# Two-layer modulated transformer trunk with attention, convolution and gated feed-forward blocks

A Trainium2 kernel in Tile, and a series of changes to it. Each change is traced through the code, then its result is given.

The kernel keeps the activations in `xT` and streams the projection weights from HBM through `Weights`: `load_to` fills the three `raw` slots by DMA, and `split_to` turns each piece marked for splitting into an F32R `whi` tile and a `wlo` remainder, `AHEAD` pieces before use. PE accumulates three products of high and low parts in the eight PSUM banks, and `act_split` parks the matching Vector subtraction for activations in `later` until `tick()` or `flush()` issues it. Modulation columns come from `ada()`, which multiplies a loaded weight tile by `cB` and sums it into `mod`; these tiles are requested ahead in queue order. Rotary tables `cc` and `sn` are built as range-reduced angles and then passed through `AF.Sin`. Tile places the semaphores and hands out slots by tag, while `tc.manual_schedule` names PE, DVE, Activation and Pool as the engines that keep the order of the code.

## The inputs

The reference program's inputs, by name, type and shape:

~~~text
x: float32 [1, 256, 2048]
c: float32 [1, 2048]
positions: int32 [1, 256]
ada_w: float32 [2, 2048, 12288]
ada_b: float32 [2, 12288]
norm_g: float32 [2, 2, 2048]
ffn_w_up: float32 [2, 2048, 11264]
ffn_conv_w: float32 [2, 3, 11264]
ffn_conv_b: float32 [2, 11264]
ffn_w_down: float32 [2, 5632, 2048]
ev_w_in: float32 [1, 2048, 4632]
ev_w_out: float32 [1, 2048, 2048]
ev_conv_w: float32 [1, 31, 1024]
ev_conv_b: float32 [1, 1024]
ev_conv_ln_g: float32 [1, 1024]
ev_conv_ln_b: float32 [1, 1024]
ev_q_norm: float32 [1, 128]
ev_k_norm: float32 [1, 3, 128]
ev_cmp_k_pos: float32 [1, 32, 128]
ev_cmp_k_w1: float32 [1, 4096, 256]
ev_cmp_k_w2: float32 [1, 256, 128]
ev_cmp_v_pos: float32 [1, 32, 128]
ev_cmp_v_w1: float32 [1, 4096, 256]
ev_cmp_v_w2: float32 [1, 256, 128]
od_w_in: float32 [1, 2048, 3584]
od_w_out: float32 [1, 2048, 2048]
od_q_norm: float32 [1, 128]
od_k_norm: float32 [1, 128]
od_sinks: float32 [1, 8]
od_gmlp_ln_g: float32 [1, 1024]
od_gmlp_ln_b: float32 [1, 1024]
od_gmlp_w_s: float32 [1, 8, 128, 128]
od_gmlp_b_s: float32 [1, 8, 128]
~~~

## The kernel

This version passes the check below. Parts that the changes do not touch are left out, as marked.

~~~python
from contextlib import ExitStack
import concourse.bass as bass
import concourse.tile as tile
from concourse import mybir
from concourse.masks import make_identity
from concourse._compat import with_exitstack
F32 = mybir.dt.float32
F32R = mybir.dt.float32r
I32 = mybir.dt.int32
AF = mybir.ActivationFunctionType
ALU = mybir.AluOpType
AX = mybir.AxisListType
ENG = mybir.EngineType
P = 128
D = 2048
T = 256
NT = 2
KD = D // P
FF = 5632
KF = FF // P
NQ = 4
QK = KF // NQ
FIRST = 4
HEADS = 8
NC = 15
L = 32
EPS = 1e-6
NEG = -1e30
SCALE = 128.0 ** -0.5
RAW = 2048
PIECE = 1024
TWO_PI = 6.283185307179586
C1 = 6.28125
C2 = 0.0019350051879882812
C3 = 3.0199159819572e-07
MAGIC = 12582912.0
AHEAD = 2
ADA_BUFS = 6
LOADS = 2
NSPLIT = 3
TAPS_ACT = 7
PRE = 5
LO_0 = 0.5
LO_1 = 0.3
LO_2 = 0.5
LO_3 = 0.6
LO_F = 0.6
ADA_1 = 0.25
ADA_2 = 0.25
ADA_3 = 0.3
ADA_F0U = 0.25
ADA_F0D = 0.25
ADA_L1 = 0.3
ADA_F1 = 0.2
CONV = 1.6
ADA_OUT = 0.4
LO_L1 = 0.5
class Weights:
    def __init__(self, nc, pool):
        self.nc, self.pool = nc, pool
        self.loads, self.pieces = [], []
        self.raw, self.parts = {}, {}
        self.nload = self.nsplit = self.taken = 0
        self.debt, self.share = 0.0, 0.0
    def want(self, src, nk, w, cuts=None):
        k0 = 0
        while k0 < nk:
            n = min(nk - k0, RAW // w)
            c = cuts
            if c is None:
                parts = -(-n // (PIECE // w))
                per = -(-n // parts)
                c = [min(per, n - u) * w for u in range(0, n, per)]
            self.loads.append((src[:, k0 * w:(k0 + n) * w], n * w))
            o = 0
# ... lines 76 to 79 left out
    def want_raw(self, src, n):
        self.loads.append((src, n))
        self.pieces.append((len(self.loads) - 1, 0, n, False))
    def load_to(self, i):
        while self.nload <= min(i, len(self.loads) - 1):
            src, n = self.loads[self.nload]
            raw = self.pool.tile([P, RAW], F32, tag="raw", name="raw")
            self.nc.sync.dma_start(raw[:, :n], src)
            self.raw[self.nload] = raw
            self.nload += 1
    def split_to(self, i):
        nc = self.nc
        while self.nsplit <= min(i, len(self.pieces) - 1):
            load, o, n, split = self.pieces[self.nsplit]
            self.load_to(load + LOADS)
            raw = self.raw[load][:, o:o + n]
            if split:
                hi = self.pool.tile([P, PIECE], F32R, tag="whi", name="whi", bufs=NSPLIT)
                lo = self.pool.tile([P, PIECE], F32R, tag="wlo", name="wlo", bufs=NSPLIT)
                nc.scalar.activation(hi[:, :n], raw, AF.Copy)
                self.debt += self.share * n
                eng = nc.vector
                if self.debt > 0:
# ... lines 103 to 105 left out
                self.parts[self.nsplit] = (hi, lo)
            else:
                self.parts[self.nsplit] = raw
            self.nsplit += 1
    def take(self):
        i = self.taken
        self.split_to(i + AHEAD)
        self.taken += 1
        return self.parts.pop(i), self.pieces[i][2]
@with_exitstack
def trunk(ctx, tc, a, out):
    nc = tc.nc
    V, S, G, PE = nc.vector, nc.scalar, nc.gpsimd, nc.tensor
    ctx.enter_context(tc.manual_schedule(engines={ENG.PE, ENG.DVE, ENG.Activation, ENG.Pool}))
    const = ctx.enter_context(tc.tile_pool(name="const", bufs=1))
    wp = ctx.enter_context(tc.tile_pool(name="wp", bufs=3))
    hm = ctx.enter_context(tc.tile_pool(name="hm", bufs=12))
    sm = ctx.enter_context(tc.tile_pool(name="sm", bufs=2))
    psum = ctx.enter_context(tc.tile_pool(name="psum", bufs=8, space=bass.MemoryType.PSUM))
    def bank():
        return psum.tile([P, 512], F32, tag="bank", name="bank")
    cc = const.tile([P, 3, P], F32, name="cc")
    sn = const.tile([P, 3, P], F32, name="sn")
    cB = const.tile([P, D], F32, name="cB")
    xT = const.tile([P, KD, T], F32, name="xT")
    adab = const.tile([P, 192], F32, name="adab")
    normg = const.tile([P, 4, KD], F32, name="normg")
    posi = const.tile([P, 3], I32, name="posi")
    inv = const.tile([P, 64], F32, name="inv")
    mod = const.tile([P, 2, 96], F32, name="mod")
    ident = const.tile([P, P], F32, name="ident")
    onesm = const.tile([P, P], F32, name="onesm")
    W = Weights(nc, wp)
    def want_out(src, first):
        for b in range(PRE):
            W.want(src[b, :, first * 1024:(first + 1) * 1024], 8, P)
        for b in range(PRE):
            W.want(src[b, :, (1 - first) * 1024:(2 - first) * 1024], 8, P)
        for b in range(PRE, KD):
            W.want(src[b], KD, P)
    def want_ffn(i):
        for kt in range(KD):
            W.want(a["wup1"][i, kt], 2 * FIRST, P)
        for q in range(NQ):
            for j in range(q * QK, (q + 1) * QK):
                if j >= FIRST:
                    for ab in range(2):
                        W.want(a["wup"][i, j - FIRST, ab], KD, P)
            for kt in range(KD):
                W.want(a["wdn"][i, q, kt], QK, P)
# ... lines 156 to 177 left out
        W.want(a["od_u"][c], KD, P)
    want_out(a["od_out"], 0)
    want_ffn(1)
    def both_parts(i, base):
        return [(i, base + 16 * (1 - j % 2) + j // 2) for j in range(32)]
    queue = both_parts(0, 0) + [(0, j) for j in range(32, 48)] + both_parts(0, 48) + [(0, j) for j in range(80, 96)]
    queue += both_parts(1, 0) + [(1, j) for j in range(32, 48)] + both_parts(1, 48) + [(1, j) for j in range(80, 96)]
    loaded = []
    done = set()
    source = [None, 2]
    def ada_load(n):
        while len(loaded) < n and queue:
            i, j = queue.pop(0)
            if (i, j) == (0, 32):
                source[1] = 2
            if source[1] > 2:
                w = source[0].tile([P, D], F32, tag="ada0", name="ada0", bufs=source[1])
            else:
                w = wp.tile([P, D], F32, tag="ada", name="ada", bufs=2)
            nc.sync.dma_start(w, a["adaw"][i, j])
            loaded.append((i, j, w))
    def ada():
        ada_load(1)
        if not loaded:
            return
        i, j, w = loaded.pop(0)
        m = mod[:, i, j:j + 1]
        V.scalar_tensor_tensor(w, w, 1.0, cB, op0=ALU.mult, op1=ALU.mult, accum_out=m)
        V.tensor_add(m, m, adab[:, i * 96 + j:i * 96 + j + 1])
        done.add((i, j))
        ada_load(source[1])
    def modulation(i, j):
        while (i, j) not in done:
            ada()
        return mod[:, i, j:j + 1]
    jobs = []
    later = []
    rate = {"ada": 0.0, "jobs": 0.0}
    credit = {"ada": 0.0, "jobs": 0.0}
    def tick():
        while later:
            later.pop(0)()
        credit["jobs"] = min(credit["jobs"] + rate["jobs"], 2.0)
        while jobs and credit["jobs"] >= 1:
            credit["jobs"] -= 1
            jobs.pop(0)()
        credit["ada"] += rate["ada"]
        while credit["ada"] >= 1:
            credit["ada"] -= 1
            ada()
    def flush():
        while later:
            later.pop(0)()
        while jobs:
            jobs.pop(0)()
    def act_split(dst, src):
        S.activation(dst[:, 0], src, AF.Copy)
        later.append(lambda: V.tensor_sub(dst[:, 1], src, dst[:, 0].bitcast(F32)))
    def mm_t(o, hi, lo, x, start, stop):
        PE.matmul(o, hi, x[:, 0], start=start, stop=False)
        PE.matmul(o, hi, x[:, 1], start=False, stop=False)
        PE.matmul(o, lo, x[:, 0], start=False, stop=stop)
    def mm_n(o, hi, lo, x, start, stop):
        for t in range(NT):
            ts_ = slice(t * P, (t + 1) * P)
            PE.matmul(o[t], x[:, 0, ts_], hi, start=start, stop=False)
            PE.matmul(o[t], x[:, 0, ts_], lo, start=False, stop=False)
            PE.matmul(o[t], x[:, 1, ts_], hi, start=False, stop=stop)
    def run_t(o, act, kts, start=True, stop=True):
        n = 0
        while n < len(kts):
            (hi, lo), w = W.take()
            for u in range(w // P):
                s_ = slice(u * P, (u + 1) * P)
                mm_t(o, hi[:, s_], lo[:, s_], act(kts[n]), start and n == 0, stop and n == len(kts) - 1)
                n += 1
            tick()
    def proj_t(act, nk=KD):
        o = bank()[:, :T]
        run_t(o, act, range(nk))
        return o
    def proj_n(width, act, at=None):
        o = [bank()[:, :width] for _ in range(NT)]
        kt = 0
# ... lines 262 to 272 left out
    def rsqrt(v, n, pr=P):
        t = sm.tile([P, 24], F32, tag="rst", name="rst")[:pr, :n]
        y = sm.tile([P, 24], F32, tag="rsy", name="rsy")[:pr, :n]
        ti = sm.tile([P, 24], I32, tag="rsi", name="rsi")[:pr, :n]
        V.tensor_scalar(ti, v.bitcast(I32), 1, None, op0=ALU.logical_shift_right)
        V.tensor_scalar(y.bitcast(I32), ti, -1.0, float(0x5F3759DF), op0=ALU.mult, op1=ALU.add)
        for _ in range(3):
            V.tensor_tensor(t, y, y, op=ALU.mult)
            V.scalar_tensor_tensor(t, v, -0.5, t, op0=ALU.mult, op1=ALU.mult)
            V.scalar_tensor_tensor(y, t, 1.5, y, op0=ALU.add, op1=ALU.mult)
        return y
    def broadcast(dst, col):
        dg = sm.tile([P, P], F32, tag="diag", name="diag")
        V.tensor_scalar(dg, ident, col, None, op0=ALU.mult)
        PE.matmul(dst, onesm, dg, start=True, stop=True)
    ssq = {}
    def square_in(kt):
        if kt == 0:
            ssq[0] = sm.tile([P, T], F32, tag="ssq", name="ssq", bufs=1)
            S.activation(ssq[0], xT[:, kt], AF.Square)
        else:
            s = sm.tile([P, T], F32, tag="sq", name="sq")
            S.activation(s, xT[:, kt], AF.Square)
            V.tensor_add(ssq[0], ssq[0], s)
    def token_rstd():
# ... lines 298 to 300 left out
        v = sm.tile([P, NT], F32, tag="rv", name="rv")
        V.tensor_scalar(v, pt[:, :NT], 1.0 / D, EPS, op0=ALU.mult, op1=ALU.add)
        r = rsqrt(v, NT)
        p = bank()
        for t in range(NT):
            broadcast(p[:, t * P:(t + 1) * P], r[:, t:t + 1])
        bc = sm.tile([P, T], F32, tag="bc", name="bc", bufs=1)
        V.tensor_copy(bc, p[:, :T])
        return bc
    class Modulated:
        def __init__(self, i, which):
            self.i, self.which, self.base = i, which, 48 * which
            self.tiles, self.n, self.open = [], 0, []
            self.gs = sm.tile([P, KD], F32, tag="gs", name="gs")
            self.bc = token_rstd()
        def begin(self):
# ... lines 317 to 320 left out
            V.scalar_tensor_tensor(gs, modulation(self.i, self.base + 16 + kt), 1.0,
                                   normg[:, 2 * self.i + self.which, c_], op0=ALU.add, op1=ALU.mult)
            sh = modulation(self.i, self.base + kt)
            if kt % 2 == 0:
                self.tiles.append(hm.tile([P, 2, 2, T], F32R, tag="hm", name="h"))
            h = self.tiles[-1][:, kt % 2]
            t = sm.tile([P, T], F32, tag="hn", name="hn")
            V.tensor_tensor(t, xT[:, kt], self.bc, op=ALU.mult)
            f = sm.tile([P, T], F32, tag="hf", name="hf")
            S.activation(f, t, AF.Identity, bias=sh, scale=gs)
            S.activation(h[:, 0], t, AF.Identity, bias=sh, scale=gs)
            self.open.append((h, f))
        def end(self):
            h, f = self.open.pop(0)
            V.tensor_sub(h[:, 1], f, h[:, 0].bitcast(F32))
        def __call__(self, kt):
            while self.n <= min(kt + 1, KD - 1) and self.n < KD:
                self.begin()
            while len(self.open) > self.n - 1 - kt:
                self.end()
            return self.tiles[kt // 2][:, kt % 2]
    def add_into_x(o, kt, i, gate):
        V.scalar_tensor_tensor(xT[:, kt], o, modulation(i, gate * 16 + kt), xT[:, kt], op0=ALU.mult, op1=ALU.add)
    def out_proj(i, mix, halves):
        pre = [bank()[:, :T] for _ in range(PRE)]
# ... lines 346 to 348 left out
        for b in range(KD):
            if b < PRE:
                run_t(pre[b], mix, halves[1], False, True)
                o = pre[b]
            else:
                o = proj_t(mix)
            add_into_x(o, b, i, 2)
            square_in(b)
    def head_squares(z, nh, s):
        pr = z.shape[0]
        junk = sm.tile([P, P], F32, tag="junk", name="junk", bufs=1)
        for h in range(nh):
            S.activation(junk[:pr], z[:, h], AF.Square, accum_out=s[:, h:h + 1])
    def head_scale(z, nh, r, gain, n):
        for h in range(nh):
            V.scalar_tensor_tensor(n[:, h], z[:, h], r[:, h:h + 1], gain(h), op0=ALU.mult, op1=ALU.mult)
    def rope(pool, n, nh, tab):
        pr = n.shape[0]
        w = pool.tile([P, 4, P], F32, tag="nr1", name="nrw", bufs=1)[:pr, :nh]
        G.tensor_tensor(w[:, :, :64], n[:, :, 64:], sn[:pr, tab:tab + 1, :64].to_broadcast([pr, nh, 64]), op=ALU.mult)
        G.tensor_tensor(w[:, :, 64:], n[:, :, :64], sn[:pr, tab:tab + 1, 64:].to_broadcast([pr, nh, 64]), op=ALU.mult)
        V.tensor_tensor(n, n, cc[:pr, tab:tab + 1].to_broadcast([pr, nh, P]), op=ALU.mult)
        V.tensor_tensor(n, n, w, op=ALU.add)
    def transposed(n, nh):
        p = bank()
        for j in range(nh):
            PE.transpose(p[:, j * P:(j + 1) * P], n[:, j], ident)
        return p[:, :nh * P].rearrange("p (a b) -> p a b", b=P)
    def mix_store():
        tiles = [None] * (KD // 2)
        def put(kt, f):
            if tiles[kt // 2] is None:
                tiles[kt // 2] = hm.tile([P, 2, 2, T], F32R, tag="hm", name="mix")
            act_split(tiles[kt // 2][:, kt % 2], f)
        return put, lambda kt: tiles[kt // 2][:, kt % 2]
    def ffn(i, last, up, down):
        with tc.tile_pool(name=f"ffn{i}", bufs=2) as fp:
            fcw = fp.tile([P, 88, 4], F32, name="fcw", bufs=1)
            nc.sync.dma_start(fcw, a["fcw"][:, i])
            h = Modulated(i, 1)
            W.share = LO_F
            def conv(o, blk, ab):
                w = fcw[:, blk]
                y = fp.tile([P, T], F32, tag=f"y{ab}", name="y")
                S.activation(y, o, AF.Identity, bias=w[:, 3:4], scale=w[:, 2:3])
                V.scalar_tensor_tensor(y[:, 1:], o[:, :T - 1], w[:, 1:2], y[:, 1:], op0=ALU.mult, op1=ALU.add)
                V.scalar_tensor_tensor(y[:, 2:], o[:, :T - 2], w[:, 0:1], y[:, 2:], op0=ALU.mult, op1=ALU.add)
                if ab == 0:
                    S.activation(y, y, AF.Silu)
                return y
            first = [bank()[:, :T] for _ in range(2 * FIRST)]
            rate["ada"] = 0.0
            for kt in range(KD):
                x = h(kt)
                (hi, lo), _ = W.take()
                for b in range(2 * FIRST):
                    s_ = slice(b * P, (b + 1) * P)
                    mm_t(first[b], hi[:, s_], lo[:, s_], x, kt == 0, kt == KD - 1)
                tick()
            for quarter in range(NQ):
                rate["ada"] = up
                gt = [None] * (QK // 2 + 1)
                for j in range(QK):
                    jj = quarter * QK + j
                    ys = []
                    for ab in range(2):
                        o = first[2 * jj + ab] if jj < FIRST else proj_t(h)
                        ys.append(conv(o, jj + ab * KF, ab))
                    V.tensor_tensor(ys[0], ys[0], ys[1], op=ALU.mult)
                    if j % 2 == 0:
                        gt[j // 2] = fp.tile([P, 2, 2, T], F32R, tag="g", name="g", bufs=8)
                    act_split(gt[j // 2][:, j % 2], ys[0])
                    if jj < FIRST:
                        flush()
                rate["ada"] = down
                flush()
                end = quarter == NQ - 1
                for kt in range(KD):
                    if end and kt == KD - 2:
                        rate["ada"] = 0.0
                    o = proj_t(lambda k: gt[k // 2][:, k % 2], QK)
                    add_into_x(o, kt, i, 5)
                    if end and last:
                        nc.sync.dma_start(out[:, kt], xT[:, kt])
                    elif end:
                        square_in(kt)
    start = tc.tile_pool(name="start", bufs=1)
    source[:] = [start.__enter__(), ADA_BUFS]
    crow = wp.tile([P, D], F32, tag="raw", name="crow")
    nc.sync.dma_start(crow[0:1], a["c"])
    nc.sync.dma_start(adab, a["adab"])
    for k in range(0, KD, 4):
        nc.sync.dma_start(xT[:, k:k + 4], a["xT"][:, k:k + 4])
    ada_load(2)
    W.load_to(0)
    ada_load(4)
    W.load_to(1)
    ada_load(ADA_BUFS)
    nc.sync.dma_start(normg, a["normg"])
    nc.sync.dma_start(posi, a["pos"])
    nc.sync.dma_start(inv, a["inv"].partition_broadcast(P))
    V.memset(onesm, 1.0)
    make_identity(nc, ident)
    for u in range(4):
        p = bank()
        PE.matmul(p, onesm[0:1, :], crow[0:1, u * 512:(u + 1) * 512], start=True, stop=True)
        S.activation(cB[:, u * 512:(u + 1) * 512], p, AF.Silu)
    for kt in range(KD):
        square_in(kt)
        if kt in (10, 13):
            ada()
    def tables():
        posf = sm.tile([P, 3], F32, name="posf", bufs=1)
        G.tensor_copy(posf, posi)
        st = source[0]
        ang = st.tile([P, 3, 64], F32, name="ang")
        k = st.tile([P, 3, 64], F32, name="angk")
        m = st.tile([P, 3, 64], F32, name="angm")
        for c in range(3):
            G.tensor_scalar(ang[:, c], inv, posf[:, c:c + 1], None, op0=ALU.mult)
        for shift, dst, bias in ((0.25, cc, TWO_PI / 4), (0.0, sn, 0.0)):
            r = dst[:, :, 64:]
            G.tensor_scalar(k, ang, 1.0 / TWO_PI, shift, op0=ALU.mult, op1=ALU.add)
            G.tensor_scalar(k, k, MAGIC, MAGIC, op0=ALU.add, op1=ALU.subtract)
            for n, c in enumerate((C1, C2, C3)):
                G.tensor_scalar(m, k, -c, None, op0=ALU.mult)
                G.tensor_tensor(r, m, r if n else ang, op=ALU.add)
            G.tensor_scalar(r, r, bias, 3.1415925, op0=ALU.add, op1=ALU.min)
            G.tensor_scalar(r, r, -3.1415925, None, op0=ALU.max)
    W.share = LO_0
    h = Modulated(0, 0)
    oc = [bank()[:, :T] for _ in range(2)]
    ok = [bank() for _ in range(NT)]
    oq = [[bank() for _ in range(NT)] for _ in range(2)]
    for kt in range(KD):
        x = h(kt)
        if kt == 6:
            tables()
        first, stop = kt == 0, kt == KD - 1
        (hi, lo), _ = W.take()
        for g in range(2):
            mm_t(oc[g], hi[:, g * P:(g + 1) * P], lo[:, g * P:(g + 1) * P], x, first, stop)
        mm_n(ok, hi[:, 256:768], lo[:, 256:768], x, first, stop)
        (hi, lo), _ = W.take()
        for c in range(2):
            s_ = slice(c * 512, (c + 1) * 512)
            mm_n(oq[c], hi[:, s_], lo[:, s_], x, first, stop)
    for dst in (cc, sn):
        S.activation(dst[:, :, 64:], dst[:, :, 64:], AF.Sin)
    G.tensor_copy(cc[:, :, :64], cc[:, :, 64:])
    G.tensor_scalar(sn[:, :, :64], sn[:, :, 64:], -1.0, None, op0=ALU.mult)
    start.__exit__(None, None, None)
    W.share = LO_1
    rate["ada"] = ADA_1
    put, mix = mix_store()
    with tc.tile_pool(name="l0", bufs=2) as lp:
        gains = lp.tile([P, 4, P], F32, name="gains", bufs=1)
        nc.sync.dma_start(gains.rearrange("p a b -> p (a b)"), a["gains"][:, :512].partition_broadcast(P))
        cvw = lp.tile([P, 8, 34], F32, name="cvw", bufs=1)
        nc.sync.dma_start(cvw, a["cvw"])
        pe = lp.tile([P, 2, L], F32, name="pe", bufs=1)
        nc.sync.dma_start(pe, a["cmp_pos"])
        G.tensor_scalar(cvw[:, :, :31], cvw[:, :, :31], 0.5, None, op0=ALU.mult)
        cm = lp.tile([P, 271], F32, name="cm", bufs=1)
        va = lp.tile([P, NC], F32, name="va", bufs=1)
        vm = lp.tile([P, NT, NC], F32, name="vm", bufs=1)
# ... lines 515 to 517 left out
        G.affine_select(cm[:, :256].rearrange("p (b k) -> p b k", b=2), cm[:, :256].rearrange("p (b k) -> p b k", b=2),
                        pattern=[[0, 2], [-1, P]], compare_op=ALU.is_ge, fill=NEG, base=0, channel_multiplier=1)
        for dst, t in ((cm[:, 256:], 0), (va, 1)):
            G.affine_select(dst, dst, pattern=[[-16, NC]], compare_op=ALU.is_ge, fill=NEG, base=P * t - 31,
                            channel_multiplier=1)
        G.affine_select(vm, vm, pattern=[[P, NT], [-16, NC]], compare_op=ALU.is_ge, fill=0.0, base=-31,
                        channel_multiplier=1)
        KT = lp.tile([P, 2, 527], F32, name="KT", bufs=1)
        qT = [lp.tile([P, 4, T], F32, tag="qT", name="qT") for _ in range(2)]
        def sigmoid2(dst, src):
            S.activation(dst, src, AF.Tanh, scale=0.5)
            V.tensor_scalar(dst, dst, 1.0, None, op0=ALU.add)
        def windows(kv, g, o, ab):
            z = lp.tile([P, T], F32, tag="k1", name="cmpz", bufs=4)
            S.activation(z, o, AF.Copy)
            for half in range(2):
                V.tensor_tensor(
                    ab[:, 16 * half:16 * half + 16, g],
                    z[:, 16 * half:16 * half + 16 * NC].rearrange("p (n l) -> p l n", l=16),
                    pe[:, kv, 16 * half:16 * half + 16].unsqueeze(2).to_broadcast([P, 16, NC]), op=ALU.add)
        def hidden(ab):
            hid = bank()[:2 * NC, :256]
# ... lines 540 to 546 left out
            hs = lp.tile([2 * NC, 256], F32, tag="k1", name="hs", bufs=4)
# ... lines 548 to 550 left out
        def second(hs):
# ... lines 552 to 554 left out
            hT = lp.tile([P, 2, 2 * NC], F32, tag="hT", name="hT", bufs=1)
# ... lines 556 to 566 left out
        def fill():
            c = len(ys)
            o = proj_t(h)
            if not glu:
                sg = lp.tile([P, T], F32, tag="sg", name="sg")
# ... lines 572 to 574 left out
            xp = lp.tile([P, 30 + T], F32, tag="xp", name="xp")
            G.memset(xp[:, :30], 0.0)
            V.scalar_tensor_tensor(xp[:, 30:], glu.pop(), 1.0, o, op0=ALU.add, op1=ALU.mult)
            y = lp.tile([P, T], F32, tag="cy", name="cy", bufs=8)
            yp = lp.tile([P, T], F32, tag="yp", name="yp", bufs=1)
# ... lines 580 to 584 left out
            def job(n):
                k = -(-len(acts) * (n + 1) // njobs) - -(-len(acts) * n // njobs)
                a0 = -(-len(acts) * n // njobs)
                for j in acts[a0:a0 + k]:
                    pr = yp if j == 0 else lp.tile([P, T], F32, tag="k1", name="pr", bufs=4)
# ... lines 590 to 592 left out
                for j in vecs[n * per:(n + 1) * per]:
                    if j == TAPS_ACT:
                        V.tensor_scalar(y, xp[:, j:j + T], cvw[:, c, j:j + 1], cvw[:, c, 31:32], op0=ALU.mult,
                                        op1=ALU.add)
                    else:
                        V.scalar_tensor_tensor(y, xp[:, j:j + T], cvw[:, c, j:j + 1], y, op0=ALU.mult, op1=ALU.add)
                if n == njobs - 1:
                    V.tensor_add(y, y, yp)
                    if c == 0:
                        norm["s"] = lp.tile([P, T], F32, name="cs", bufs=1)
# ... lines 603 to 609 left out
        def mean():
            S.activation(norm["s"], norm["s"], AF.Copy, scale=1.0 / 896)
            mu = bank()
            PE.matmul(mu[:, :T], onesm, norm["s"], start=True, stop=True)
            norm["m0"] = lp.tile([P, T], F32, name="m0", bufs=1)
            S.activation(norm["m0"], mu[:, :T], AF.Copy)
            norm["s2"] = sm.tile([P, T], F32, tag="ssq", name="cs2", bufs=1)
            for c in range(7):
                jobs.append(lambda c=c: centre(c))
        def centre(c):
            V.tensor_sub(ys[c], ys[c], norm["m0"])
            s2 = norm["s2"]
            if c == 0:
                S.activation(s2, ys[c], AF.Square)
            else:
                q2 = lp.tile([P, T], F32, tag="k1", name="q2", bufs=4)
                S.activation(q2, ys[c], AF.Square)
                (V if c == 7 else G).tensor_add(s2, s2, q2)
        def layer_norm():
            s2 = norm["s2"]
# ... lines 630 to 634 left out
            mz = sm.tile([P, 2, NT], F32, tag="mz", name="mz")
            V.tensor_scalar(mz.rearrange("p a b -> p (a b)"), pt[:, :4], 1.0 / 1024, None, op0=ALU.mult)
            v_ = sm.tile([P, NT], F32, tag="rv", name="lv")
            V.tensor_tensor(v_, mz[:, 0], mz[:, 0], op=ALU.mult)
            V.scalar_tensor_tensor(v_, mz[:, 1], EPS, v_, op0=ALU.add, op1=ALU.subtract)
            r = rsqrt(v_, NT)
            V.tensor_tensor(mz[:, 0], mz[:, 0], r, op=ALU.mult)
# ... lines 642 to 645 left out
            def normed(c):
                V.tensor_tensor(ys[c], ys[c], bc[:, :T], op=ALU.mult)
                V.tensor_tensor(ys[c], ys[c], bc[:, T:], op=ALU.subtract)
                S.activation(ys[c], ys[c], AF.Silu, bias=cvw[:, c, 33:34], scale=cvw[:, c, 32:33])
            normed(0)
            for c in range(8):
                if c < 7:
                    normed(c + 1)
                put(c, ys[c])
                flush()
        ab = [hm.tile([P, L, 2, NC], F32, tag="hm", name="ab")]
        for g in range(2):
            windows(0, g, oc[g], ab[0])
        zs = [z.rearrange("p (a b) -> p a b", b=P) for z in (*ok, *oq[0], *oq[1])]
        s24 = sm.tile([P, 6, 4], F32, tag="s24", name="s24")
        for i in range(6):
            head_squares(zs[i], 4, s24[:, i])
        flat = s24.rearrange("p a b -> p (a b)")
        V.tensor_scalar(flat, flat, 1.0 / P, EPS, op0=ALU.mult, op1=ALU.add)
        r = rsqrt(flat, 24)
        V.tensor_scalar(r[:, 8:], r[:, 8:], SCALE, None, op0=ALU.mult)
        ns = []
        for i in range(6):
            if i % 2 == 0:
                ns.append(hm.tile([P, NT, 4, P], F32, tag="hm", name="n"))
            gain = (lambda j: gains[:, 2 + j // 2]) if i < 2 else (lambda j: gains[:, 0])
            head_scale(zs[i], 4, r[:, 4 * i:4 * i + 4], gain, ns[-1][:, i % 2])
        o = [proj_t(h)]
# ... lines 674 to 680 left out
        ab.append(hm.tile([P, L, 2, NC], F32, tag="hm", name="ab"))
        for g in range(2):
            windows(1, g, o[g], ab[1])
        vn = lp.tile([P, NT, 536], F32, name="vn", bufs=1)
# ... lines 685 to 692 left out
        gate = lp.tile([P, NT, HEADS, 3], F32, name="gate", bufs=1)
        sigmoid2(gate.rearrange("p t h b -> p t (h b)"), vn[:, :, 256:280])
        W.share = LO_2
        rate.update(ada=ADA_2, jobs=CONV)
        hs = hidden(ab[0])
        fill()
        kc = second(hs)
        s2 = sm.tile([P, 4], F32, tag="nrs", name="nrs")[:NC, :2]
        head_squares(kc, 2, s2)
        V.tensor_scalar(s2, s2, 1.0 / P, EPS, op0=ALU.mult, op1=ALU.add)
        r = rsqrt(s2, 2, NC)
        n = lp.tile([NC, 2, P], F32, tag="k1", name="nkc", bufs=4)
# ... lines 705 to 713 left out
        vcn = lp.tile([NC, 2, P], F32, name="vcn", bufs=1)
        S.activation(vcn, kc, AF.Copy)
        def vblk(t, branch, g):
            o_ = (0 if branch == 0 else 280) + g * P
            return vn[:, t, o_:o_ + P]
        def scores(hd):
# ... lines 720 to 722 left out
            for t in range(NT):
# ... lines 724 to 726 left out
                sc2 = lp.tile([P, t + 1, 271], F32, tag=f"sc{t}", name="sc")
                sc = sc2[:, 0]
                nm = sm.tile([P, 3], F32, tag="nm", name="nm", bufs=4)
                if t == 0:
                    V.tensor_tensor(sc, s1[:, :271], cm, op=ALU.add)
                else:
                    s2 = bank()
                    PE.matmul(s2[:, :256], lhs, KT[:, g, 271:], start=True, stop=True)
                    S.activation(sc[:, :256], s1[:, :256], AF.Copy)
                    V.tensor_tensor(sc[:, 256:271], s1[:, 256:271], va, op=ALU.add)
                    V.tensor_tensor(sc2[:, 1, :256], s2[:, :256], cm[:, :256], op=ALU.add)
                both = sc2[:, :, :256].rearrange("p t (b k) -> p b t k", b=2)
                cmp_ = sc[:, 256:271]
                V.tensor_reduce(nm[:, 0:1], cmp_, axis=AX.X, op=ALU.max, negate=True)
                V.tensor_reduce(nm[:, 1:3], both, axis=AX.XY, op=ALU.max, negate=True)
                su = sm.tile([P, 3], F32, tag="su", name="su", bufs=4)
                for b in range(2):
                    S.activation(both[:, b], both[:, b], AF.Exp, bias=nm[:, 1 + b:2 + b], accum_out=su[:, 1 + b:2 + b])
                S.activation(cmp_, cmp_, AF.Exp, bias=nm[:, 0:1], accum_out=su[:, 0:1])
                parts.append((both, cmp_, su))
            return parts
        def weigh(hd, parts):
            for t, (both, cmp_, su) in enumerate(parts):
                V.tensor_scalar(su, su, 2.0, None, op0=ALU.mult)
                V.reciprocal(su, su)
                V.tensor_tensor(su, su, gate[:, t, hd], op=ALU.mult)
                for b in range(2):
                    S.activation(both[:, b], both[:, b], AF.Copy, scale=su[:, 1 + b:2 + b])
                V.scalar_tensor_tensor(cmp_, cmp_, su[:, 0:1], vm[:, t], op0=ALU.mult, op1=ALU.mult)
        def turned(parts):
            pT = lp.tile([P, 6, P], F32, tag="pT", name="pT", bufs=1)
            o = bank()
            for t, (both, cmp_, _) in enumerate(parts):
                pp = bank()
                for kt in range(t + 1):
# ... lines 762 to 765 left out
                if t == 0:
                    S.activation(pt, pp[:, :256], AF.Copy)
                else:
                    V.tensor_copy(pt, pp)
            pC = lp.tile([NC, T], F32, tag="pC", name="pC", bufs=1)
            S.activation(pC, o[:NC, 2 * P:], AF.Copy)
            return o, pT, pC
        def outputs(hd, o, pT, pC):
            g = hd // 4
            PE.matmul(o[:, :T], vcn[:, g], pC, start=True, stop=False)
            for t in range(NT):
                for kt in range(t + 1):
                    for b in range(2):
                        PE.matmul(o[:, t * P:(t + 1) * P], vblk(kt, b, g), pT[:, 2 * t + 2 * kt + b],
                                  start=False, stop=t == 1 and kt == 1 and b == 1)
            put(8 + hd, o[:, :T])
        W.share = LO_3
        rate["ada"] = ADA_3
        cur = scores(0)
        weigh(0, cur)
        for hd in range(HEADS):
# ... lines 787 to 792 left out
            if hd < 7:
                tick()
                weigh(hd + 1, cur)
                fill()
        rate["ada"] = 0.0
        steps = out_proj(0, mix, (range(8, 16), range(8)))
        flush()
        next(steps)
        flush()
        centre(7)
        layer_norm()
        rate["ada"] = ADA_OUT
        for _ in steps:
            pass
        flush()
    ffn(0, False, ADA_F0U, ADA_F0D)
    flush()
    h = Modulated(1, 0)
    rate["ada"] = 0.0
    W.share = LO_L1
    put, mix = mix_store()
    with tc.tile_pool(name="l1", bufs=2) as lp:
        gains = lp.tile([P, 2, P], F32, name="gains1", bufs=1)
        nc.sync.dma_start(gains.rearrange("p a b -> p (a b)"), a["gains"][:, 512:].partition_broadcast(P))
        sk = lp.tile([P, HEADS], F32, name="sk", bufs=1)
        nc.sync.dma_start(sk, a["sinks"].partition_broadcast(P))
        ws = lp.tile([P, 8, P], F32, name="ws", bufs=1)
        nc.sync.dma_start(ws, a["od_ws"])
        bs = lp.tile([P, 8, P], F32, name="bs", bufs=1)
        nc.sync.dma_start(bs.rearrange("p a b -> p (a b)"), a["od_bs"].partition_broadcast(P))
        cm = lp.tile([P, P], F32, name="cm1", bufs=1)
        wm = lp.tile([P, P], F32, name="wm", bufs=1)
        nsk = lp.tile([P, HEADS], F32, name="nsk", bufs=1)
        KT = lp.tile([P, 2, T], F32, name="KT1", bufs=1)
        vn = lp.tile([P, NT, 256], F32, name="vn1", bufs=1)
        qT = [lp.tile([P, 4, T], F32, tag="qT", name="qT1") for _ in range(2)]
        v = lp.tile([P, NT, 1024], F32, name="gv", bufs=1)
        def heads(o, nh, scale, gain, dst):
            zs = [o[t][:, :nh * P].rearrange("p (a b) -> p a b", b=P) for t in range(NT)]
            s = sm.tile([P, 6, 4], F32, tag="s24", name="s24")[:, :NT, :nh]
            for t in range(NT):
                head_squares(zs[t], nh, s[:, t])
            V.tensor_scalar(s, s, 1.0 / P, EPS, op0=ALU.mult, op1=ALU.add)
            s8 = sm.tile([P, 8], F32, tag="s8", name="s8")[:, :NT * nh]
            V.tensor_copy(s8.rearrange("p (a b) -> p a b", b=nh), s)
# ... lines 838 to 840 left out
            n = lp.tile([P, NT, 4, P], F32, tag="n1", name="n1", bufs=1)
# ... lines 842 to 859 left out
        def finish(gen):
            for _ in gen:
                pass
# ... lines 863 to 867 left out
        def scores1(hd):
# ... lines 869 to 871 left out
            for t in range(NT):
# ... lines 873 to 875 left out
                sc = lp.tile([P, w], F32, tag=f"sc{t}", name="sc1")
# ... lines 877 to 879 left out
                nm = sm.tile([P, 1], F32, tag="nm", name="nm1", bufs=4)
                V.tensor_reduce(nm, sc, axis=AX.X, op=ALU.max, negate=True)
                V.tensor_tensor(nm, nm, nsk[:, hd:hd + 1], op=ALU.min)
                su = sm.tile([P, 2], F32, tag="su", name="su1", bufs=4)
# ... lines 884 to 887 left out
        def weigh1(parts):
            for sc, su in parts:
                V.tensor_add(su[:, 0:1], su[:, 0:1], su[:, 1:2])
                V.reciprocal(su[:, 0:1], su[:, 0:1])
                S.activation(sc, sc, AF.Copy, scale=su[:, 0:1])
        def turned1(parts):
            pp = bank()
            for t, (sc, _) in enumerate(parts):
                for kt in range(t + 1):
                    c0 = t * P if kt == 0 else 2 * P
                    PE.transpose(pp[:, c0:c0 + P], sc[:, kt * P:(kt + 1) * P], ident)
            pT = lp.tile([P, 384], F32, tag="pT", name="pT1", bufs=1)
            V.tensor_copy(pT, pp[:, :384])
            return pT
        def outputs1(hd, pT):
            g = hd // 4
            o = bank()
            PE.matmul(o[:, :T], vn[:, 0, g * P:(g + 1) * P], pT[:, :T], start=True, stop=False)
            PE.matmul(o[:, P:T], vn[:, 1, g * P:(g + 1) * P], pT[:, T:], start=False, stop=True)
            put(hd, o[:, :T])
        state = {"hd": 0, "parts": None}
        def stage(kt=None):
            if kt is not None and kt % 4:
                return
            hd, parts = state["hd"], state["parts"]
            pT = turned1(parts) if hd else None
            if hd < HEADS:
                state["parts"] = scores1(hd)
            if hd:
                outputs1(hd - 1, pT)
            if hd < HEADS:
                weigh1(state["parts"])
            state["hd"] += 1
# ... lines 921 to 929 left out
        def token_norm():
            st = sm.tile([P, NT, 2, 6], F32, tag="bst", name="bst")
            mv = sm.tile([P, NT, 2], F32, tag="bmv", name="bmv")
# ... lines 933 to 936 left out
            e = sm.tile([P, NT], F32, tag="bve", name="bve")
# ... lines 938 to 942 left out
            for j, op in ((0, ALU.mult), (1, ALU.add)):
                ln = lp.tile([P, 1024], F32, tag="ln", name="ln", bufs=1)
# ... lines 945 to 948 left out
        def gated(c):
            p = bank()
            for t in range(NT):
                PE.matmul(p[:, t * P:(t + 1) * P], v[:, t, c * P:(c + 1) * P], ws[:, c], start=True, stop=True)
            y = lp.tile([P, NT, P], F32, tag="gy", name="gy", bufs=1)
            V.tensor_tensor(y, p[:, :T].rearrange("p (t k) -> p t k", k=P), bs[:, c:c + 1].to_broadcast([P, NT, P]),
                            op=ALU.add)
            V.tensor_tensor(us[c], y.rearrange("p t k -> p (t k)"), us[c], op=ALU.mult)
        for c in range(8):
            o = proj_t(h)
            u = lp.tile([P, T], F32, tag="gu", name="gu", bufs=8)
# ... lines 960 to 985 left out
    def cols(v):
        v = v.reshape(v.shape[:-1] + (-1, P))
        return c(np.moveaxis(v, -1, 0))
    def blocks(w):
        k, n = w.shape
        return c(w.reshape(k // P, P, n // P, P).transpose(2, 1, 0, 3)).reshape(n // P, P, k)
    def rows(w):
        k, n = w.shape
        return c(w.reshape(k // P, P, n).transpose(1, 0, 2)).reshape(P, -1)
# ... lines 995 to 1037 left out
def kernel(**inputs):
# ... lines 1039 to 1043 left out
    aps = {k: nc.dram_tensor(k, v.shape, mybir.dt.from_np(v.dtype), kind="ExternalInput").ap()
           for k, v in arrays.items()}
    out = nc.dram_tensor("out", (P, KD, T), F32, kind="ExternalOutput").ap()
# ... lines 1047 to 1052 left out
~~~

## The check

Each version is built for the chip and then run in the instruction-level simulator with its race detector on. The run must end, and the outputs must be finite and agree with the reference within bounds. A version can fail by a data race (a PSUM bank conflict among them), a semaphore race, a deadlock, NaN or inf, wrong values, a read of memory that it has not written, or a refusal by the build. The simulator fills memory that was never written with NaN and refuses most reads of bytes that still belong to an earlier tile. Tile gives a tile its slot at its first write; tiles of one tag take their slots in the order in which the code first writes them, while other ready work may be reordered; a deadlock over slots is found when the kernel is built.

## Change 1, to the kernel above

~~~diff
--- before.py
+++ after.py
@@ -40,7 +40,7 @@
 NSPLIT = 3
 TAPS_ACT = 7
 PRE = 5
-LO_0 = 0.5
+LO_0 = 1.0
 LO_1 = 0.3
 LO_2 = 0.5
 LO_3 = 0.6
@@ -205,7 +205,7 @@
         V.scalar_tensor_tensor(w, w, 1.0, cB, op0=ALU.mult, op1=ALU.mult, accum_out=m)
         V.tensor_add(m, m, adab[:, i * 96 + j:i * 96 + j + 1])
         done.add((i, j))
-        ada_load(source[1])
+        ada_load(2)
     def modulation(i, j):
         while (i, j) not in done:
             ada()
~~~

The change raises `LO_0` from 0.5 to 1.0 and makes `ada()` refill `loaded` to two tiles instead of `source[1]`. Two things are to be checked: whether every `ada0` tile has been loaded and consumed before `start.__exit__` closes its pool, and whether `split_to` still writes each `wlo` tile before its matmuls under the larger `W.share`.

The queue begins with `both_parts(0, 0)`: 32 entries in the order (0, 16), (0, 0), (0, 17), (0, 1) and on; entry 33 is `(0, 32)`. The start loads six, one per `ada0` slot. `ada()` runs twice in the `square_in` loop, and `begin` then asks for `16 + kt` and `kt`, the queue's own order, until `h(14)` has begun `kt` 15. With `ada_load(2)`, `loaded` shrinks from six to two, and from the fifth call on each `ada()` requests one tile. The 31st call pops `(0, 32)` and switches to `wp`. So 32 `ada0` tiles meet 32 `ada()` calls, all in the code before `start.__exit__`.

In `split_to` the share enters through `self.debt += self.share * n` and the test `if self.debt > 0:`, beside the choice of `eng`. The pair is then stored in `self.parts`, and `take` returns it after `self.split_to(i + AHEAD)`. Whichever engine writes `lo`, its matmuls come later in the code and Tile makes them wait. One `take` has pieces i to i+2 split, three tiles for `NSPLIT = 3` slots.

Verdict: it passes the check.

Result: the version passed the check.

## Change 2, on top of change 1

~~~diff
--- before.py
+++ after.py
@@ -35,12 +35,11 @@
 C3 = 3.0199159819572e-07
 MAGIC = 12582912.0
 AHEAD = 2
-ADA_BUFS = 6
 LOADS = 2
 NSPLIT = 3
 TAPS_ACT = 7
 PRE = 5
-LO_0 = 1.0
+LO_0 = 0.5
 LO_1 = 0.3
 LO_2 = 0.5
 LO_3 = 0.6
@@ -184,16 +183,10 @@
     queue += both_parts(1, 0) + [(1, j) for j in range(32, 48)] + both_parts(1, 48) + [(1, j) for j in range(80, 96)]
     loaded = []
     done = set()
-    source = [None, 2]
     def ada_load(n):
         while len(loaded) < n and queue:
             i, j = queue.pop(0)
-            if (i, j) == (0, 32):
-                source[1] = 2
-            if source[1] > 2:
-                w = source[0].tile([P, D], F32, tag="ada0", name="ada0", bufs=source[1])
-            else:
-                w = wp.tile([P, D], F32, tag="ada", name="ada", bufs=2)
+            w = wp.tile([P, D], F32, tag="ada", name="ada", bufs=2)
             nc.sync.dma_start(w, a["adaw"][i, j])
             loaded.append((i, j, w))
     def ada():
@@ -418,8 +411,6 @@
                     if j % 2 == 0:
                         gt[j // 2] = fp.tile([P, 2, 2, T], F32R, tag="g", name="g", bufs=8)
                     act_split(gt[j // 2][:, j % 2], ys[0])
-                    if jj < FIRST:
-                        flush()
                 rate["ada"] = down
                 flush()
                 end = quarter == NQ - 1
@@ -432,58 +423,51 @@
                         nc.sync.dma_start(out[:, kt], xT[:, kt])
                     elif end:
                         square_in(kt)
-    start = tc.tile_pool(name="start", bufs=1)
-    source[:] = [start.__enter__(), ADA_BUFS]
+    nc.sync.dma_start(posi, a["pos"])
+    nc.sync.dma_start(inv, a["inv"].partition_broadcast(P))
     crow = wp.tile([P, D], F32, tag="raw", name="crow")
     nc.sync.dma_start(crow[0:1], a["c"])
-    nc.sync.dma_start(adab, a["adab"])
     for k in range(0, KD, 4):
         nc.sync.dma_start(xT[:, k:k + 4], a["xT"][:, k:k + 4])
+    nc.sync.dma_start(adab, a["adab"])
+    nc.sync.dma_start(normg, a["normg"])
     ada_load(2)
-    W.load_to(0)
-    ada_load(4)
     W.load_to(1)
-    ada_load(ADA_BUFS)
-    nc.sync.dma_start(normg, a["normg"])
-    nc.sync.dma_start(posi, a["pos"])
-    nc.sync.dma_start(inv, a["inv"].partition_broadcast(P))
     V.memset(onesm, 1.0)
     make_identity(nc, ident)
     for u in range(4):
         p = bank()
         PE.matmul(p, onesm[0:1, :], crow[0:1, u * 512:(u + 1) * 512], start=True, stop=True)
         S.activation(cB[:, u * 512:(u + 1) * 512], p, AF.Silu)
+    posf = sm.tile([P, 3], F32, name="posf", bufs=1)
+    V.tensor_copy(posf, posi)
+    for c in range(3):
+        ang = sm.tile([P, 64], F32, tag="hn", name="ang")
+        V.tensor_scalar(ang, inv, posf[:, c:c + 1], None, op0=ALU.mult)
+        for shift, dst, bias in ((0.25, cc, TWO_PI / 4), (0.0, sn, 0.0)):
+            k = sm.tile([P, 64], F32, tag="hf", name="angk")
+            r = dst[:, c, 64:]
+            V.tensor_scalar(k, ang, 1.0 / TWO_PI, shift, op0=ALU.mult, op1=ALU.add)
+            V.tensor_scalar(k, k, MAGIC, MAGIC, op0=ALU.add, op1=ALU.subtract)
+            V.scalar_tensor_tensor(r, k, -C1, ang, op0=ALU.mult, op1=ALU.add)
+            V.scalar_tensor_tensor(r, k, -C2, r, op0=ALU.mult, op1=ALU.add)
+            V.scalar_tensor_tensor(r, k, -C3, r, op0=ALU.mult, op1=ALU.add)
+            V.tensor_scalar(r, r, bias, 3.1415925, op0=ALU.add, op1=ALU.min)
+            V.tensor_scalar(r, r, -3.1415925, None, op0=ALU.max)
     for kt in range(KD):
         square_in(kt)
-        if kt in (10, 13):
-            ada()
-    def tables():
-        posf = sm.tile([P, 3], F32, name="posf", bufs=1)
-        G.tensor_copy(posf, posi)
-        st = source[0]
-        ang = st.tile([P, 3, 64], F32, name="ang")
-        k = st.tile([P, 3, 64], F32, name="angk")
-        m = st.tile([P, 3, 64], F32, name="angm")
-        for c in range(3):
-            G.tensor_scalar(ang[:, c], inv, posf[:, c:c + 1], None, op0=ALU.mult)
-        for shift, dst, bias in ((0.25, cc, TWO_PI / 4), (0.0, sn, 0.0)):
-            r = dst[:, :, 64:]
-            G.tensor_scalar(k, ang, 1.0 / TWO_PI, shift, op0=ALU.mult, op1=ALU.add)
-            G.tensor_scalar(k, k, MAGIC, MAGIC, op0=ALU.add, op1=ALU.subtract)
-            for n, c in enumerate((C1, C2, C3)):
-                G.tensor_scalar(m, k, -c, None, op0=ALU.mult)
-                G.tensor_tensor(r, m, r if n else ang, op=ALU.add)
-            G.tensor_scalar(r, r, bias, 3.1415925, op0=ALU.add, op1=ALU.min)
-            G.tensor_scalar(r, r, -3.1415925, None, op0=ALU.max)
-    W.share = LO_0
+    for c in range(3):
+        for dst in (cc, sn):
+            S.activation(dst[:, c, 64:], dst[:, c, 64:], AF.Sin)
+        G.tensor_copy(cc[:, c, :64], cc[:, c, 64:])
+        G.tensor_scalar(sn[:, c, :64], sn[:, c, 64:], -1.0, None, op0=ALU.mult)
     h = Modulated(0, 0)
     oc = [bank()[:, :T] for _ in range(2)]
     ok = [bank() for _ in range(NT)]
     oq = [[bank() for _ in range(NT)] for _ in range(2)]
+    W.share = LO_0
     for kt in range(KD):
         x = h(kt)
-        if kt == 6:
-            tables()
         first, stop = kt == 0, kt == KD - 1
         (hi, lo), _ = W.take()
         for g in range(2):
@@ -493,11 +477,6 @@
         for c in range(2):
             s_ = slice(c * 512, (c + 1) * 512)
             mm_n(oq[c], hi[:, s_], lo[:, s_], x, first, stop)
-    for dst in (cc, sn):
-        S.activation(dst[:, :, 64:], dst[:, :, 64:], AF.Sin)
-    G.tensor_copy(cc[:, :, :64], cc[:, :, 64:])
-    G.tensor_scalar(sn[:, :, :64], sn[:, :, 64:], -1.0, None, op0=ALU.mult)
-    start.__exit__(None, None, None)
     W.share = LO_1
     rate["ada"] = ADA_1
     put, mix = mix_store()
~~~

The change drops the `start` pool, loads modulation weights through two `ada` slots, builds the rotary tables on the Vector engine up front, and removes a `flush()` from `ffn`. Two things are to be checked: whether `ang` and `angk` share the `hn` and `hf` slots safely with `Modulated`, and whether each `y0` tile's deferred `act_split` subtraction is issued before its slot is needed again.

The three `ang` and six `angk` tiles go through two slots each. The Vector engine writes and reads all of them, and each last reader, the `-C1` line for `ang` and the `-C3` line for `k`, stands before the next tile that needs the slot and before `Modulated`. That sharing holds.

Tag `y0` has two slots in `ffn0`. `act_split` leaves the subtraction that reads `ys[0]` in `later`. For `jj` 0 to 3, `o` comes from `first`, so the `tick()` inside `run_t` is first reached at `jj` 4, and the `flush()` between them is gone. At `jj` 2, `S.activation(y, o, AF.Identity, ...)` writes a third `y0` tile while both slots are held, the older until the subtraction of `jj` 0. In code order that subtraction follows `V.scalar_tensor_tensor(y[:, 1:], ...)` of `jj` 2. `tc.manual_schedule` names DVE, and the Trainium skill's PSUM page calls the VectorE queue strict FIFO. That instruction waits for the same `S.activation`, so the circle is closed. Later Scalar splits and Vector products, which free `raw` and `ada` slots, stall behind it.

Verdict: it deadlocks.

Result: the version deadlocked.

~~~text
DeadlockException: Deadlock detected!
Tile ada_5719 (needed by I-5720, InstDMACopy from kernel.py::190) is waiting for a slot of tag 'ada' (without tag= or offset=, a tile's tag is its name) of pool 'wp' (bufs=2); all of that tag's slots are held by ada_5564, ada_5569.
Tile raw_5755 (needed by I-5756, InstDMACopy from kernel.py::86) is waiting for a slot of tag 'raw' (without tag= or offset=, a tile's tag is its name) of pool 'wp' (bufs=3); all of that tag's slots are held by raw_5532, raw_5577, raw_5683.
Tile y_5659 (needed by I-5660, InstActivation from kernel.py::386) is waiting for a slot of tag 'y0' of pool 'ffn0' (bufs=2); all of that tag's slots are held by y_5636, y_5648.
If the tiles on a line above must be live at the same time, raise bufs= for their tag or give some of them another tag.
[cut]
~~~

## Change 3, to the kernel above

~~~diff
--- before.py
+++ after.py
@@ -40,7 +40,7 @@
 NSPLIT = 3
 TAPS_ACT = 7
 PRE = 5
-LO_0 = 0.5
+LO_0 = 1.0
 LO_1 = 0.3
 LO_2 = 0.5
 LO_3 = 0.6
@@ -188,12 +188,7 @@
     def ada_load(n):
         while len(loaded) < n and queue:
             i, j = queue.pop(0)
-            if (i, j) == (0, 32):
-                source[1] = 2
-            if source[1] > 2:
-                w = source[0].tile([P, D], F32, tag="ada0", name="ada0", bufs=source[1])
-            else:
-                w = wp.tile([P, D], F32, tag="ada", name="ada", bufs=2)
+            w = wp.tile([P, D], F32, tag="ada", name="ada", bufs=2)
             nc.sync.dma_start(w, a["adaw"][i, j])
             loaded.append((i, j, w))
     def ada():
~~~

The change raises `LO_0` to 1.0 and takes every `ada_load` tile from the two-slot `ada` tag of `wp`, and the depth `source[1]` no longer falls from six to two at `(0, 32)`. Two things are to be checked: whether `ada` loads requested up to six ahead can wait for slots without holding back the `normg` and `raw` loads, and whether Pool can carry its `wlo` subtractions alongside `tables()` without a circular wait.

`loaded` may hold six entries while `ada` has two slots, so the DMA of entry n+2 waits until `V.scalar_tensor_tensor(w, w, 1.0, cB, ...)` has read entry n. `loaded.pop(0)` consumes in load order, and that instruction needs entry n and `cB`, not a later entry. `normg` is a `const` tile and `raw` is another tag. The DMAs are on `nc.sync`, which the set given to `tc.manual_schedule` does not name, and among these `ada`, `raw` and `normg` tiles first-write order binds only those of one tag. The ready `normg` and `raw` loads therefore pass the waiting `ada` loads, and `gs` for `kt` 0 gets `normg` before the third entry is consumed.

`tables()` reads `posi`, `inv` and values that it wrote itself, and writes `cc` and `sn`. Before `kt` 6, twelve `take` calls split pieces 0 to 13. Piece 13 reuses the `wlo` slot of piece 10, whose matmuls stand earlier, at `kt` 5. Those matmuls read `h` and weights; `cc` and `sn` are next read by `AF.Sin` after the loop. Each Pool wait thus points to earlier code.

Verdict: it passes the check.

Result: the version passed the check.

## Change 4, on top of change 3

~~~diff
--- before.py
+++ after.py
@@ -35,12 +35,11 @@
 C3 = 3.0199159819572e-07
 MAGIC = 12582912.0
 AHEAD = 2
-ADA_BUFS = 6
 LOADS = 2
 NSPLIT = 3
 TAPS_ACT = 7
 PRE = 5
-LO_0 = 1.0
+LO_0 = 0.5
 LO_1 = 0.3
 LO_2 = 0.5
 LO_3 = 0.6
@@ -184,7 +183,6 @@
     queue += both_parts(1, 0) + [(1, j) for j in range(32, 48)] + both_parts(1, 48) + [(1, j) for j in range(80, 96)]
     loaded = []
     done = set()
-    source = [None, 2]
     def ada_load(n):
         while len(loaded) < n and queue:
             i, j = queue.pop(0)
@@ -200,7 +198,7 @@
         V.scalar_tensor_tensor(w, w, 1.0, cB, op0=ALU.mult, op1=ALU.mult, accum_out=m)
         V.tensor_add(m, m, adab[:, i * 96 + j:i * 96 + j + 1])
         done.add((i, j))
-        ada_load(source[1])
+        ada_load(2)
     def modulation(i, j):
         while (i, j) not in done:
             ada()
@@ -427,58 +425,51 @@
                         nc.sync.dma_start(out[:, kt], xT[:, kt])
                     elif end:
                         square_in(kt)
-    start = tc.tile_pool(name="start", bufs=1)
-    source[:] = [start.__enter__(), ADA_BUFS]
+    nc.sync.dma_start(posi, a["pos"])
+    nc.sync.dma_start(inv, a["inv"].partition_broadcast(P))
     crow = wp.tile([P, D], F32, tag="raw", name="crow")
     nc.sync.dma_start(crow[0:1], a["c"])
-    nc.sync.dma_start(adab, a["adab"])
     for k in range(0, KD, 4):
         nc.sync.dma_start(xT[:, k:k + 4], a["xT"][:, k:k + 4])
+    nc.sync.dma_start(adab, a["adab"])
+    nc.sync.dma_start(normg, a["normg"])
     ada_load(2)
-    W.load_to(0)
-    ada_load(4)
     W.load_to(1)
-    ada_load(ADA_BUFS)
-    nc.sync.dma_start(normg, a["normg"])
-    nc.sync.dma_start(posi, a["pos"])
-    nc.sync.dma_start(inv, a["inv"].partition_broadcast(P))
     V.memset(onesm, 1.0)
     make_identity(nc, ident)
     for u in range(4):
         p = bank()
         PE.matmul(p, onesm[0:1, :], crow[0:1, u * 512:(u + 1) * 512], start=True, stop=True)
         S.activation(cB[:, u * 512:(u + 1) * 512], p, AF.Silu)
+    posf = sm.tile([P, 3], F32, name="posf", bufs=1)
+    V.tensor_copy(posf, posi)
+    for c in range(3):
+        ang = sm.tile([P, 64], F32, tag="hn", name="ang")
+        V.tensor_scalar(ang, inv, posf[:, c:c + 1], None, op0=ALU.mult)
+        for shift, dst, bias in ((0.25, cc, TWO_PI / 4), (0.0, sn, 0.0)):
+            k = sm.tile([P, 64], F32, tag="hf", name="angk")
+            r = dst[:, c, 64:]
+            V.tensor_scalar(k, ang, 1.0 / TWO_PI, shift, op0=ALU.mult, op1=ALU.add)
+            V.tensor_scalar(k, k, MAGIC, MAGIC, op0=ALU.add, op1=ALU.subtract)
+            V.scalar_tensor_tensor(r, k, -C1, ang, op0=ALU.mult, op1=ALU.add)
+            V.scalar_tensor_tensor(r, k, -C2, r, op0=ALU.mult, op1=ALU.add)
+            V.scalar_tensor_tensor(r, k, -C3, r, op0=ALU.mult, op1=ALU.add)
+            V.tensor_scalar(r, r, bias, 3.1415925, op0=ALU.add, op1=ALU.min)
+            V.tensor_scalar(r, r, -3.1415925, None, op0=ALU.max)
     for kt in range(KD):
         square_in(kt)
-        if kt in (10, 13):
-            ada()
-    def tables():
-        posf = sm.tile([P, 3], F32, name="posf", bufs=1)
-        G.tensor_copy(posf, posi)
-        st = source[0]
-        ang = st.tile([P, 3, 64], F32, name="ang")
-        k = st.tile([P, 3, 64], F32, name="angk")
-        m = st.tile([P, 3, 64], F32, name="angm")
-        for c in range(3):
-            G.tensor_scalar(ang[:, c], inv, posf[:, c:c + 1], None, op0=ALU.mult)
-        for shift, dst, bias in ((0.25, cc, TWO_PI / 4), (0.0, sn, 0.0)):
-            r = dst[:, :, 64:]
-            G.tensor_scalar(k, ang, 1.0 / TWO_PI, shift, op0=ALU.mult, op1=ALU.add)
-            G.tensor_scalar(k, k, MAGIC, MAGIC, op0=ALU.add, op1=ALU.subtract)
-            for n, c in enumerate((C1, C2, C3)):
-                G.tensor_scalar(m, k, -c, None, op0=ALU.mult)
-                G.tensor_tensor(r, m, r if n else ang, op=ALU.add)
-            G.tensor_scalar(r, r, bias, 3.1415925, op0=ALU.add, op1=ALU.min)
-            G.tensor_scalar(r, r, -3.1415925, None, op0=ALU.max)
-    W.share = LO_0
+    for c in range(3):
+        for dst in (cc, sn):
+            S.activation(dst[:, c, 64:], dst[:, c, 64:], AF.Sin)
+        G.tensor_copy(cc[:, c, :64], cc[:, c, 64:])
+        G.tensor_scalar(sn[:, c, :64], sn[:, c, 64:], -1.0, None, op0=ALU.mult)
     h = Modulated(0, 0)
     oc = [bank()[:, :T] for _ in range(2)]
     ok = [bank() for _ in range(NT)]
     oq = [[bank() for _ in range(NT)] for _ in range(2)]
+    W.share = LO_0
     for kt in range(KD):
         x = h(kt)
-        if kt == 6:
-            tables()
         first, stop = kt == 0, kt == KD - 1
         (hi, lo), _ = W.take()
         for g in range(2):
@@ -488,11 +479,6 @@
         for c in range(2):
             s_ = slice(c * 512, (c + 1) * 512)
             mm_n(oq[c], hi[:, s_], lo[:, s_], x, first, stop)
-    for dst in (cc, sn):
-        S.activation(dst[:, :, 64:], dst[:, :, 64:], AF.Sin)
-    G.tensor_copy(cc[:, :, :64], cc[:, :, 64:])
-    G.tensor_scalar(sn[:, :, :64], sn[:, :, 64:], -1.0, None, op0=ALU.mult)
-    start.__exit__(None, None, None)
     W.share = LO_1
     rate["ada"] = ADA_1
     put, mix = mix_store()
~~~

The change removes `source` and the `start` pool, limits modulation loads to two ahead, and builds the rotary tables on the Vector engine before `Modulated(0, 0)`. Two things are to be checked: whether every `ada` load finds its slot released by an `ada()` that does not depend on that load, and whether `cc` and `sn` hold range-reduced angles, from intact `hn` and `hf` tiles, when `AF.Sin` reads them.

`ada_load(2)` fills the two `ada` slots with queue entries 1 and 2. An `ada()` pops the oldest entry n, issues `V.scalar_tensor_tensor(w, w, 1.0, cB, ...)` on it, and only then calls `ada_load(2)`, which requests entry n+2. The slot for that DMA is the one entry n held, and its last reader already stands in the code. That reader needs entry n and `cB`, both loaded or computed from earlier lines, so the wait never points at the load itself. `begin` asks for `16 + kt` and then `kt`, the order of `both_parts(0, 0)`.

For each of three `c`, `ang` takes an `hn` slot and two `k` tiles take `hf` slots, two slots per tag. The third tile of either tag comes after the first one's last reader, all on Vector. The `-C1` line writes `r` from `k` and `ang`, the `-C2` and `-C3` lines refine it, and the last two clamp it to ±3.1415925. Six such passes cover `cc[:, c, 64:]` and `sn[:, c, 64:]`, exactly the six regions that the `AF.Sin` lines read afterwards. `Modulated` takes `hn` and `hf` only after these reads.

Verdict: it passes the check.

Result: the version passed the check.
